# A change to a kernel

A Trainium2 kernel in raw Bass. Each change is traced through the code before it is run; then its result is given, and at the end why.

## The inputs

From the reference program:

~~~python
D_MODEL = 1024
BATCH = 1
SEQ = 1024
DEPTH = 1
GLA_HEADS = 4
GLA_DK = 64
GLA_DV = 128
GLA_KEY_W = GLA_HEADS * GLA_DK
GLA_VAL_W = GLA_HEADS * GLA_DV
GLA_GATE_RANK = 16
GLA_GATE_NORMALIZER = 16.0
GLA_CHUNK = 64
POOL_GROUPS = 4
POOL_WINDOWS = (2, 4, 8, 16)
POOL_W = D_MODEL // 2
POOL_GW = POOL_W // POOL_GROUPS
IN_WIDTHS = (GLA_KEY_W, GLA_KEY_W, GLA_VAL_W, GLA_VAL_W, GLA_GATE_RANK, POOL_W, D_MODEL, D_MODEL)
D_IN = sum(IN_WIDTHS)
N_GROUPS = 4
EXPERTS_PER_GROUP = 8
N_EXPERTS = N_GROUPS * EXPERTS_PER_GROUP
TOP_K_IN_GROUP = 2
D_EXPERT = 256
MOE_BLOCK = 128
NORM_EPS = 1e-6
MIX_WIDTH = D_MODEL
CONV_WIDTH = MIX_WIDTH // 2
ATTN_HEADS = 8
HEAD_DIM = (MIX_WIDTH - CONV_WIDTH) // ATTN_HEADS
ATTN_WIDTH = ATTN_HEADS * HEAD_DIM
CONV_K = 3
DILATED_CONFIGS = ((128, 1), (512, 4), (2048, 16))
Q_BLOCK = 128
NUM_BUCKETS = 32
MAX_DISTANCE = 1024
EPS = 1e-6
NEG = -1e30
_drawn_inputs = setup_inputs
def setup_inputs(seed=0):
    out = dict(first_inputs(seed))
    for name, value in second_inputs(seed + 1).items():
        if name != "x":
            out[name + "_2"] = value
    return out
def setup_inputs(seed=0):
    import zlib
    import numpy as np
    out = dict(_drawn_inputs(seed))
    spreads = {}
    factors = {'b_router_group': 7.763,
     'b_router_expert': 3.416,
     'conv_b_2': 8.0,
     'q_norm_w_2': 8.0,
     'k_norm_w_2': 8.0,
     'rel_bias_2': 3.091}
    for name, (base, spread) in spreads.items():
        noise = np.random.default_rng([zlib.crc32(name.encode()), seed]).standard_normal(out[name].shape)
        drawn = base * np.exp(spread * noise) if base else spread * noise
        out[name] = __import__('jax').numpy.asarray(drawn.astype(out[name].dtype))
    for name, factor in factors.items():
        out[name] = (out[name] * factor).astype(out[name].dtype)
    return out
~~~

## The kernel

This version passes the check below. Parts that the changes do not touch are left out, as marked.

~~~python
import numpy as np
import concourse.bass as bass
from concourse import mybir
F32 = mybir.dt.float32
F32R = mybir.dt.float32r
BF16 = mybir.dt.bfloat16
I32 = mybir.dt.int32
U32 = mybir.dt.uint32
ALU = mybir.AluOpType
ACTF = mybir.ActivationFunctionType
AX_X = mybir.AxisListType.X
P = 128
T = 1024
D = 1024
# ... lines 15 to 18 left out
NE = 32
# ... lines 20 to 23 left out
KB = 1024
NU = 64
# ... lines 26 to 30 left out
    same = (p[:, None] // 64) == (p[None, :] // 64)
# ... lines 32 to 43 left out
    order = ["ident", "cumtri", "blk", "upper", "ones", "inv", "iota", "base", "tok"]
    at, n = {}, 0
    for k in order:
        at[k] = (n, c[k].shape[1])
# ... lines 48 to 79 left out
class Tile:
    def __init__(self, k, name, pieces, slot, raw, hi, lo, after):
        tag = "_".join(str(x) for x in name)
        self.name, self.pieces, self.sem, self.after = name, pieces, f"w{slot}", after
# ... lines 84 to 87 left out
class Kernel:
# ... lines 89 to 93 left out
        self.ps = nc.alloc_psum_tensor("ps", [P, 8, 512], F32)
        self.banks, self.had, self.holder = {}, {}, [None] * 8
        self.nbank, self.kept = 0, set()
# ... lines 97 to 104 left out
    def sb(self, name, shape, dt, off):
        return self.nc.alloc_sbuf_tensor_at(name, shape, dt, offset=self.base + off)
# ... lines 107 to 111 left out
    def hit(self, name, key=None, step=1):
        if name not in self.count:
            self.count[name] = Count(self.nc, name, step)
        c = self.count[name]
        c.n += step
        if self.dry:
            c.value[key] = c.n
        assert key is None or c.value[key] == c.n, (name, key)
        return c.sem, step
    def dma(self, name, key=None):
        return self.hit(name, key, 16)
    def at(self, name, key=None):
        if self.dry:
            return None, 0
        return self.count[name].sem, self.count[name].value[key]
# ... lines 127 to 150 left out
    def add_tile(self, name, pieces, slot, raw, hi, lo, after=None):
        self.tile[name] = Tile(self, name, pieces, slot, raw, hi, lo, after)
# ... lines 153 to 155 left out
def part_views(k, name, places):
    first = min(places)
# ... lines 158 to 161 left out
def constants_and_vectors(k):
    sb = k.sb
# ... lines 164 to 179 left out
    k.sgd = k.dram("sgd", [2 * D, T])
    k.h2d = k.dram("h2d", [T, D])
    k.y2d = k.dram("y2d", [2 * T, D])
    k.gad = k.dram("gad", [8, NGA + NGB])
    k.x1d = k.dram("x1d", [T, D])
    k.x2d = k.dram("x2d", [T, D])
# ... lines 186 to 188 left out
def block_one(k):
    sb, a = k.sb, k.a
# ... lines 191 to 202 left out
    k.xt = [sb(f"xt{i}", [P, D], F32, 143 * KB + i * 4 * KB) for i in range(NT)]
    k.xs = [sb(f"xs{i}", [P, D], F32, 175 * KB + i * 4 * KB) for i in range(2)]
    k.g1b = sb("g1b", [P, D], F32, 183 * KB)
    k.jk = [sb(f"jk{i}", [P, D], F32, 87 * KB + i * 4 * KB) for i in range(2)]
# ... lines 207 to 227 left out
    for i, p in enumerate(pieces):
        here = k.sb("wA_second", [P, 8, 256], F32, 119 * KB) if i == 1 else raw[0]
        k.add_tile(("A", i), p, 1 if i == 1 else 0, here, hi[i % 2], lo[i % 2], ("full", ends[i - 2]) if i >= 2 else None)
# ... lines 231 to 238 left out
    raw = [k.sb(f"wO_raw{i}", [P, 8, 256], F32, x * KB) for i, x in enumerate((87, 79))]
    hi, lo = (part_views(k, f"wO_{n}", [x * KB for x in at]) for n, at in (("hi", (111, 47, 95, 63)), ("lo", (119, 55, 103, 71))))
    after = [("full", ends[19])] + [("full", ends[20])] * 3
    for i in range(4):
        k.add_tile(("O", i), col_tile(a["w_out"], 256 * i), 1 - i % 2, raw[i % 2], hi[i], lo[i], after[i])
    k.x1 = sb("x1", [P, NT, D], F32, 15 * KB)
    k.h2 = [sb(f"h2{i}", [P, D], F32, 79 * KB + i * 4 * KB) for i in range(2)]
    k.h2T = [sb(f"h2T{i}", [P, KC, P], F32, 87 * KB + i * 4 * KB) for i in range(2)]
    k.g2b = sb("g2b", [P, D], F32, 201 * KB)
# ... lines 248 to 306 left out
def w_view(kind, w):
    if kind == "d":
        return w.rearrange("(p j) (q n) -> p (j q) n", j=2, n=256)
    return w.rearrange("(p k) n -> p k n", p=P)
def e_used(name):
    kind, e = name
    return ("e_used", ("u" if kind == "g" else kind, e))
# ... lines 314 to 317 left out
def experts(k):
    sb, a = k.sb, k.a
    order = [("g", 0), ("u", 0), ("g", 1), ("u", 1)]
    for e in range(NE):
        if e + 2 < NE:
            order += [("g", e + 2), ("u", e + 2)]
        order.append(("d", e))
    k.worder = order
# ... lines 326 to 337 stand in the diff
    k.olo_w = [k.elo[4], k.elo[0], k.sb("wE_lo_o", [P, 8, 256], F32R, 135 * KB)]
    k.splits, n = [], 5
    for e in range(NE + 1):
        mine = []
        for _ in range(3):
            if n < len(order) and n - 5 <= (k.wat["g", e + 1] if e + 1 < NE else len(order)):
                mine.append(n)
                n += 1
        k.splits.append(mine)
# ... lines 347 to 355 stand in the diff
    pieces = []
    for c in range(4):
        for o1, o2 in ((0, 1024), (512, 1536)):
            pieces.append([(0, 8, 0, 128, w2[:, o1 + c * P:o1 + (c + 1) * P].rearrange("(k p) n -> p k n", p=P)),
# ... lines 360 to 364 left out
    ends += [("qk", 2 * j + 1) for j in range(4)] + [("vz", max(c, 1), 7) for c in range(4)]
    k.b_ends = ends
    raw = [k.sb(f"wB_raw{i}", [P, 8, 256], F32, x * KB) for i, x in enumerate((193, 169))]
    hi, lo = (part_views(k, f"wB_{n}", [x * KB for x in at]) for n, at in (("hi", (143, 159, 175)), ("lo", (151, 185, 183, 167))))
    for i, p in enumerate(pieces):
        r = 1 if i % 2 and 3 <= i < 12 else 0
        place = {0: (2, 2), 1: (1, 3), 12: (0, 0), 13: (1, 3)}.get(i, (i % 2, i % 2))
        free = {0: None, 1: ("full", ("vz", 1, 7)), 2: ("full", ("vz", 1, 7)), 3: ("full", ends[1]), 12: e_used(order[-5]),
# ... lines 373 to 379 stand in the diff
            slot, here = 3 - 2 * r, raw[r]
        k.add_tile(("B", i), p, slot, here, hi[place[0]], lo[place[1]], e_used(order[-3]) if i == 0 else free)
    k.xr = [sb(f"xr{i}", [P, D], F32, x * KB) for i, x in enumerate((31, 35, 39, 43, 67, 71, 191, 195))]
    k.yg = [[sb(f"yg{j}{i}", [P, D], F32, 15 * KB + (2 * (1 - i) + j) * 4 * KB) for i in range(2)] for j in range(2)]
    k.hs = [sb(f"hs{i}", [P, D], F32, 47 * KB + i * 4 * KB) for i in range(2)]
    k.ug = [sb(f"ug{i}", [P, D], F32, 59 * KB + i * 4 * KB) for i in range(2)]
# ... lines 386 to 404 left out
    k.vs = [sb(f"vs{i}", [P, 256], F32, o) for i, o in enumerate((203 * KB, 204 * KB, 12032, 13056))]
    k.tb = [sb(f"tbias{h}", [P, 736], F32, 49 * KB + h * 2944) for h in range(8)]
    k.edge = sb("edge", [P, 8, 64], F32, 72 * KB)
    k.kr = [sb(f"kr{m}", [P, 4, T // 4], F32, x * KB) for m, x in enumerate((74, 79, 185, 189))]
# ... lines 409 to 424 left out
    k.yc1 = [sb(f"yc1{x}", [P, 4, P], F32R, at * KB) for x, at in enumerate((141, 167))]
    raw = [k.sb(f"wC_raw{i}", [P, 8, 256], F32, x * KB) for i, x in enumerate((15, 63))]
    hi, lo = (part_views(k, f"wC_{n}", [x * KB for x in at]) for n, at in (("hi", (83, 193, 159)), ("lo", (91, 175, 101))))
    for i in range(4):
        r = 1 if i == 2 else 0
        k.add_tile(("C", i), col_tile(k.a["w_out_2"], 256 * i), 2 * r, raw[r], hi[i % 3], lo[i % 3],
# ... lines 431 to 433 left out
def load_tile(k, sp, name):
    t = k.tile[name]
    for j, (k0, k1, c0, c1, src) in enumerate(t.pieces):
        sp.dma_start(t.raw[:, k0:k1, c0:c1], src).then_inc(*k.dma(t.sem, (name, j)))
def round_tile(k, act, name):
# ... lines 439 to 442 left out
    act.activation(t.hi[:, 0:t.kk, 0:t.cc], t.raw[:, 0:t.kk, 0:t.cc], ACTF.Copy).then_inc(*k.hit("w_hi", name))
# ... lines 444 to 447 left out
def rest_tile(k, dve, name):
    t = k.tile[name]
    dve.wait_ge(*k.at("w_hi", name))
    dve.tensor_tensor(t.lo[:, 0:t.kk, 0:t.cc], t.raw[:, 0:t.kk, 0:t.cc], t.hi[:, 0:t.kk, 0:t.cc],
                      ALU.subtract).then_inc(*k.hit("w_lo", name))
def product_channels(k, pe, key, name, c0, X, nk, k0=0, parts=((0, 512), (512, 512))):
    t, bk = k.tile[name], k.bank(key, 2)
    for c in range(nk):
        for j, (x, y) in enumerate(((t.hi, X[0]), (t.hi, X[1]), (t.lo, X[0]))):
# ... lines 457 to 460 left out
def product_tokens(k, pe, key, name, lhs, order=tuple(range(KC)), parts=(0, KC)):
    t, bk = k.tile[name], k.bank(key, 1)
    for n in range(*parts):
        c = order[n]
        for j, (x, w) in enumerate(TERMS):
# ... lines 466 to 468 left out
def product_pair(k, pe, key, names, lhs, order=tuple(range(KC)), parts=(0, KC)):
    bk = k.bank(key, 1)
    t, u = (k.tile[x] for x in names)
    for n in range(*parts):
        c = order[n]
        for j, (x, w) in enumerate(TERMS):
# ... lines 475 to 486 left out
def tensor_norm1(k, pe):
# ... lines 488 to 495 left out
    def values(c, i):
# ... lines 497 to 500 left out
        pe.wait_ge(*k.at("w_lo", ("A", c)))
# ... lines 502 to 508 left out
    def first_values(i):
# ... lines 510 to 513 left out
        for j, (x, w) in enumerate(((0, 0), (1, 0), (0, 1))):
# ... lines 515 to 519 left out
            else:
                pe.wait_ge(*k.at("w_lo", ("A", 0)))
# ... lines 522 to 529 left out
    tensor_idle(k, pe, "first", 3)
# ... lines 531 to 552 left out
def tensor_project(k, pe):
# ... lines 554 to 557 left out
    for tile in range(2):
        pe.wait_ge(*k.at("w_lo", ("A", 2 + tile)))
        for m in range(2):
            channels(("u", 2 * tile + m), 2 + tile, m)
    pe.wait_ge(*k.at("w_lo", ("A", 4)))
    channels(("al",), 4, 0)
    for j, name in enumerate("qk"):
        pe.wait_ge(*k.at("w_lo", ("A", 5 + j)))
        for m in range(2):
            channels((name, m), 5 + j, m)
    for c in range(8):
        pe.wait_ge(*k.at("w_lo", ("A", 7 + c)))
# ... lines 570 to 607 left out
def tensor_states(k, pe, c4):
    if c4 == 0:
        pe.wait_ge(*k.at("act_emptied", ("kk", 1)))
        pe.wait_ge(*k.at("act_emptied", ("v", 1, 7)))
# ... lines 612 to 624 left out
def tensor_gla(k, pe):
    def rows(c, i):
        key = ("r", c, i)
        if i == 0:
            pe.wait_ge(*k.at("w_lo", ("A", 15 + c)))
# ... lines 630 to 706 left out
def last_half(name, h):
    return (name, 7) if h else (name, 7, "first")
def tensor_branches(k, pe):
    k.nbank = 2
    for tt in range(4):
        name = ("A", 17 + tt)
        pe.wait_ge(*k.at("w_lo", name))
# ... lines 714 to 734 left out
def tensor_out(k, pe):
    def out_proj(i, tt, parts=(0, KC)):
        key = ("op", i, tt)
        if parts[0] == 0:
            for n in ((1, 2) if tt == 2 else (tt,)):
                pe.wait_ge(*k.at("w_lo", ("O", n)))
# ... lines 741 to 757 left out
    k.kept = set(keep)
# ... lines 759 to 770 left out
    def turn(i, first, last):
        key = ("h2", i) if first == 0 else ("h2_last",)
        bk = k.bank(key, 2 if first == 0 else 1)
# ... lines 774 to 776 left out
        for c in range(first, last):
            ins = pe.transpose(k.ps[:, bk + (c // 4 if first == 0 else 0), (c % 4) * P:(c % 4 + 1) * P], k.h2[i % 2][:, c * P:(c + 1) * P], k.ident)
        ins.then_inc(*k.hit("full", key))
    def logits(i, first=0, last=KC):
        if first == 0:
# ... lines 782 to 784 left out
            pe.wait_ge(*k.at("act_emptied", ("h2", i)))
        for c in range(first, last):
            if i == NT - 1 and c == 6:
                pe.wait_ge(*k.at("act_emptied", ("h2_last",)))
# ... lines 789 to 820 left out
    k.kept = set()
# ... lines 822 to 828 left out
    return (0, 256) if g.offset < u.offset else (256, 0)
def tensor_up(k, pe, q, one, other, first, last):
    for c in range(first, last):
        for j, (x, w) in enumerate(TERMS):
# ... lines 833 to 840 stand in the diff
def tensor_turn_act(k, pe, q):
    v = k.sgm[q][:].rearrange("p (f j) -> p j f", j=2)
    for j in range(2):
        ins = pe.transpose(k.ps[:, 4, j * P:(j + 1) * P], v[:, j, :], k.ident)
# ... lines 845 to 847 left out
def tensor_down(k, pe, q, parts, b=5, halves=(0, 1)):
    wv = [x[:].rearrange("p (j h q) n -> p j h (q n)", j=2, h=2) for x in parts]
    for half in halves:
        for f in range(2):
            for j, (x, w) in enumerate(TERMS):
                ins = pe.matmul(k.ps[:, b + half, :], k.aT[q][x][:, f, :], wv[w][:, f, half, :],
                                start=(f == 0 and j == 0), stop=(f == 1 and j == 2))
    return ins
def tensor_experts(k, pe):
# ... lines 857 to 861 left out
    def first_up(one, other):
        for j, (x, w) in enumerate(TERMS):
            if j == 1:
                pe.wait_ge(*k.at("w_lo", ("u", 0)))
# ... lines 866 to 870 left out
    def up(e):
# ... lines 872 to 874 left out
        pe.wait_ge(*k.at("w_lo", g.name))
# ... lines 876 to 880 left out
        pe.wait_ge(*k.at("w_lo", u.name))
# ... lines 882 to 893 left out
    def down(e):
# ... lines 895 to 898 left out
        elif e > 0:
            pe.wait_ge(*k.at("ya_first", e - 2 if e == NE - 1 else e - 1))
        pe.wait_ge(*k.at("w_lo", t.name))
# ... lines 902 to 942 left out
def tensor_last_norm(k, pe):
# ... lines 944 to 952 left out
    def values(i, parts):
        names, key = (("B", 12), ("B", 13)), ("vz", 1, i)
        if parts[0] == 0:
            pe.wait_ge(*k.at("dve_emptied", ("hs", i)))
            for name in names:
                pe.wait_ge(*k.at("w_lo", name))
# ... lines 959 to 961 left out
    def first_values():
        names, key = (("B", 12), ("B", 13)), ("vz", 1, 0)
# ... lines 964 to 967 left out
        for name in names:
            pe.wait_ge(*k.at("w_lo", name))
        pe.wait_ge(*k.at("hi_made", ("hs_hi", 0)))
        for j, (x, w) in enumerate(TERMS):
# ... lines 972 to 983 left out
    for i in range(1, NT):
# ... lines 985 to 987 left out
        values(i, (4, 8)).then_inc(*k.hit("full", ("vz", 1, i)))
def tensor_project2(k, pe):
    for n in range(8):
        pe.wait_ge(*k.at("w_lo", ("B", n)))
# ... lines 992 to 1006 left out
    for j in range(8):
        name, key = ("B", 8 + j // 2), ("qk", j)
        k.put(key, 2 * (j % 3), 2)
        for t in k.emptied(key):
            pe.wait_ge(*t)
        pe.wait_ge(*k.at("w_lo", name))
# ... lines 1013 to 1019 stand in the diff
        for i in range(NT):
            if c == 2 and i == 2:
                means(7)
            if c == 2 and i == 6:
# ... lines 1024 to 1029 stand in the diff
                pe.wait_ge(*t)
            product_tokens(k, pe, key, name, lambda x, d: k.H2[x][:, d, i * P:(i + 1) * P]).then_inc(*k.hit("full", key))
    k.kept = set()
def tensor_head_scores(k, pe, u):
# ... lines 1034 to 1036 left out
    blk, ch = k.units[u][0], k.units[u][1] // 2
# ... lines 1038 to 1045 left out
    for r in range(4):
        for side, (p0, s, qv) in enumerate(sides):
# ... lines 1048 to 1056 left out
def tensor_attention(k, pe):
    ps = k.ps
# ... lines 1059 to 1067 left out
        blk, h = k.units[u]
# ... lines 1069 to 1086 left out
    for i in range(NT):
        pe.wait_ge(*k.at("act_emptied", ("vz", 3, i)))
    turn(0)
    for u in range(2, NU + 6, 2):
        if u < NU:
            tensor_head_scores(k, pe, u)
        if 2 < u < NU + 2:
            turn(u - 2)
        if 3 <= u < NU + 3:
            out(u - 3)
        if 2 <= u < NU + 2:
            turn(u - 1)
            if u == NU:
                k.holder, k.nbank = [None] * 8, 0
                tensor_final_first(k, pe, 0, (0, 4))
            out(u - 2)
        if u == NU:
            tensor_final_first(k, pe, 1, (0, 4))
        if 12 <= u < NU and u % 8 == 4:
# ... lines 1106 to 1114 left out
def tensor_final_first(k, pe, i, parts):
    key, bk = ("f", 0, i), k.bank(("f", 0, i), 1)
    if parts[0] == 0:
        banks = [("biased", NU - 4), ("biased", NU - 3), ("biased", NU - 1), ("PT_dve", NU - 2), ("PT_act", NU - 1), ("at_lo", 6), ("at_lo", 7), ("biased", NU - 1)]
        pe.wait_ge(*k.at("w_lo", ("C", 0)))
# ... lines 1120 to 1124 left out
    for n in range(*parts):
        c = FINAL_ORDER[n]
        for j, (x, w) in enumerate(TERMS):
# ... lines 1128 to 1130 left out
def tensor_final(k, pe):
# ... lines 1132 to 1135 left out
    for tt in (2, 3):
        for n in ((1, 2) if tt == 2 else (tt,)):
            pe.wait_ge(*k.at("w_lo", ("C", n)))
# ... lines 1139 to 1147 left out
def scalar_norm1(k, act):
# ... lines 1149 to 1161 left out
    def high(i):
        act.wait_ge(*k.at("full", ("x", i)))
        bk = k.bank(("x", i))
        act.activation(k.hhi[:, :, i * P:(i + 1) * P], k.ps[:, bk:bk + 2, :].rearrange("p b (k t) -> p (b k) t", t=P),
                       ACTF.Copy).then_inc(*k.hit("hi_made", ("h_hi", i)))
    def value(c, i):
        key = ("v", c, i)
        act.wait_ge(*k.at("full", key))
        act.activation(k.vt[:, i, c * 256:c * 256 + 256], k.ps[:, k.bank(key), 0:256], ACTF.Copy).then_inc(*k.hit("act_emptied", key))
    def both_values(i):
        key = ("v", 1, i)
        act.wait_ge(*k.at("full", key))
        act.activation(k.vt[:, i, :], k.ps[:, k.bank(key), :], ACTF.Copy).then_inc(*k.hit("act_emptied", key))
# ... lines 1175 to 1204 left out
def scalar_project(k, act):
# ... lines 1206 to 1209 left out
    for tile in range(2):
        round_tile(k, act, ("A", tile + 3))
        for m in range(2):
            g = 2 * tile + m
            act.activation(k.uT[g][:, 16:16 + T], pair(("u", g)), ACTF.Copy).then_inc(*k.hit("act_emptied", ("u", g)))
    for tile in (5, 6, 7):
        round_tile(k, act, ("A", tile))
    for c in range(8):
        round_tile(k, act, ("A", 8 + c))
        for m in range(2):
            j = 2 * c + m
            src = pair(("gate", j))
            if j >= 2:
                act.wait_ge(*k.at(f"sg{j % 2}_out", j - 2))
            act.activation(k.stage[j % 2][:], src, ACTF.Sigmoid).then_inc(*k.hit("act_emptied", ("gate", j)))
# ... lines 1225 to 1232 left out
def scalar_pre_decay(k, act, hf):
# ... lines 1234 to 1239 left out
    act.activation(k.a_[:], bps, ACTF.Exp, scale=-1.0 / 16).then_inc(*k.hit("act_emptied", ("b", hf)))
def scalar_pre_keys(k, act, hf):
    act.wait_ge(*k.at("full", ("kk", hf)))
    kb = k.bank(("kk", hf))
    act.activation(flat(k.kend[:, 4 * hf:4 * hf + 4]), flat(k.ps[:, kb:kb + 2, :]), ACTF.Copy).then_inc(*k.hit("act_emptied", ("kk", hf)))
def scalar_gla(k, act):
    def rows(c, i):
# ... lines 1247 to 1253 left out
        act.activation(dst, src, ACTF.Silu).then_inc(*k.hit("act_emptied", key))
# ... lines 1255 to 1275 left out
    for g in range(4):
# ... lines 1277 to 1281 left out
        act.activation(k.mhi[:, g, :], flat(k.ps[:, bk:bk + 2, :]), ACTF.Copy, scale=k.vecs[:, g:g + 1]).then_inc(*k.hit("hi_made", ("m_hi", g)))
def scalar_split_o(k, act, i):
    act.wait_ge(*k.at("full", ("ot", i)))
    src = k.ps[:, k.bank(("ot", i)), :].rearrange("p (h t) -> p h t", h=4)
    act.activation(k.ohi[:, :, i * P:(i + 1) * P], src, ACTF.Copy).then_inc(*k.hit("hi_made", ("o_hi", i)))
def scalar_branches(k, act):
    act.wait_ge(*k.at("dve_emptied", ("pm", 3)))
    for tt in range(4):
# ... lines 1290 to 1293 left out
        for mm in range(2):
            m = 2 * tt + mm
            if m < 7:
                act.wait_ge(*k.at("merged", ("merged", m)))
                act.activation(merged_at(k, 0, m), by_halves(k.sg[0][m % 2][:]), ACTF.Copy).then_inc(*k.hit("hi_made", ("merged_hi", m)))
    for h in range(2):
        act.wait_ge(*k.at("merged", last_half("merged", h)))
        t = slice(512 * h, 512 * h + 512)
        act.activation(k.gg[:, 2 * h, 7, :], k.sg[0][1][:, t], ACTF.Copy).then_inc(*k.hit("hi_made", last_half("merged_hi", h)))
def scalar_out(k, act):
    def square(i, c0, c1, scale, to, key):
        if i >= 2:
            act.wait_ge(*k.at("logits", i - 2))
        act.wait_ge(*k.at("dve_emptied", ("op", i, 3 if c1 == D else 2)))
        act.activation(flat(k.h2T[i % 2][:])[:, c0:c1], k.x1[:, i, c0:c1], ACTF.Square, scale=scale,
                       accum_out=k.stat[:, to:to + 1]).then_inc(*k.hit("squared", key))
    def turned(i):
# ... lines 1311 to 1313 left out
        act.activation(k.h2T[i % 2][:, 0:n], flat(k.ps[:, bk:bk + 2, :]).rearrange("p (k t) -> p k t", t=P)[:, 0:n],
                       ACTF.Copy).then_inc(*k.hit("act_emptied", ("h2", i)))
# ... lines 1316 to 1318 left out
    def scaled(i):
# ... lines 1320 to 1322 left out
        act.activation(k.h2[i % 2][:], k.h2[i % 2][:], ACTF.Copy, scale=k.stat[:, 48 + i:49 + i]).then_inc(*k.hit("rows_scaled", ("h2_scaled", i)))
    for i in range(1, 4):
        round_tile(k, act, ("O", i))
    for i in range(NT - 1):
# ... lines 1327 to 1329 left out
        square(i, 0, D, 1.0, 48 + i, ("h2_squared", i))
        root(i)
        if i == 3:
            round_tile(k, act, k.worder[0])
        if i == 5:
            round_tile(k, act, k.worder[1])
# ... lines 1336 to 1340 left out
    square(i, 768, D, 1.0 / 32, 49 + i, ("h2_squared", i))
    act.wait_ge(*k.at("full", ("h2_last",)))
    act.wait_ge(*k.at("squared", ("h2_squared", i)))
    act.activation(k.h2T[i % 2][:, 6:8], k.ps[:, k.bank(("h2_last",)), 256:512].rearrange("p (k t) -> p k t", t=P),
                   ACTF.Copy).then_inc(*k.hit("act_emptied", ("h2_last",)))
    root(i)
    scaled(i)
def scalar_experts(k, act):
    def turned(e):
# ... lines 1350 to 1353 left out
        act.activation(k.xT[q][0][:], k.ps[:, 0:2, :].rearrange("p b (k t) -> p (b k) t", t=P), ACTF.Copy).then_inc(*k.hit("xT_hi", e))
    def gate(e):
# ... lines 1356 to 1360 left out
        act.activation(k.sgm[q][:], k.ps[:, 2 + q, c0:c0 + 256], ACTF.Silu).then_inc(*k.hit("silu", e))
    def act_turned(e):
        q = e % 2
        act.wait_ge(*k.at("act_turned", e))
        if e >= 2:
# ... lines 1366 to 1382 stand in the diff
    act.activation(k.gx[:], k.gx[:], ACTF.Exp).then_inc(*k.hit("route_scalar", "group_exp"))
    act.activation(k.w12[:, 1, :], k.w12[:, 1, :], ACTF.Exp).then_inc(*k.hit("route_scalar", "expert_exp"))
    turned(0)
    turned(1)
    round_tile(k, act, k.worder[4])
    gate(0)
    for e in range(NE - 1):
        for j, n in enumerate(k.splits[e]):
            if j == len(k.splits[e]) - 1 and e + 2 < NE:
                turned(e + 2)
            round_tile(k, act, k.worder[n])
# ... lines 1394 to 1403 left out
def scalar_overflow(k, act, j):
    if j == 0:
        results_out(k, act)
    for s in range(3):
        act.wait_ge(*k.at(f"o_w{s}_in", j))
        act.activation(k.ohi_w[s][:], k.oraw[s % 2][:], ACTF.Copy).then_inc(*k.hit("o_scalar", ("o_w_hi", (j, s))))
    act.wait_ge(*k.at("o_tensor", ("o_turned", j)))
    act.activation(k.xT[0][0][:], k.ps[:, 0:2, :].rearrange("p b (k t) -> p (b k) t", t=P), ACTF.Copy).then_inc(*k.hit("o_scalar", ("o_xT_hi", j)))
    act.wait_ge(*k.at("o_tensor", ("o_up", j)))
    act.activation(k.sgm[0][:], k.ps[:, 2, 0:256], ACTF.Silu).then_inc(*k.hit("o_scalar", ("o_silu", j)))
    act.wait_ge(*k.at("o_tensor", ("o_act_turned", j)))
    act.activation(k.aT[0][0][:], k.ps[:, 4, 0:256].rearrange("p (j t) -> p j t", j=2), ACTF.Copy).then_inc(*k.hit("o_scalar", ("o_aT_hi", j)))
    act.wait_ge(*k.at("o_tensor", ("o_down", j)))
    act.activation(k.ya[0][:, 0:512], k.ps[:, 5, :], ACTF.Copy).then_inc(*k.hit("o_scalar", ("o_ya_first", j)))
    act.wait_ge(*k.at("o_ya_out", j))
def scalar_last_norm(k, act):
# ... lines 1420 to 1430 left out
    def scaled(i):
# ... lines 1432 to 1436 left out
        act.activation(k.hs[i % 2][:], k.xr[i][:], ACTF.Copy, scale=k.stat[:, 65 + 2 * i:66 + 2 * i]).then_inc(*k.hit("scaled", ("hs_scaled", i)))
    def turned(i):
        act.wait_ge(*k.at("full", ("hs", i)))
        bk = k.bank(("hs", i))
        act.activation(k.khi[:, :, i * P:(i + 1) * P], k.ps[:, bk:bk + 2, :].rearrange("p b (k t) -> p (b k) t", t=P),
                       ACTF.Copy).then_inc(*k.hit("hi_made", ("hs_hi", i)))
# ... lines 1443 to 1461 left out
def take_tokens(k, act, c, i, n):
    key, c0 = (("vz", 1, i), 256 * c) if c < 2 else (("vz", c, i), 0)
    if n >= 4:
        act.wait_ge(*k.at(f"vz{n % 4}_out", n - 4))
    act.wait_ge(*k.at("full", key))
    act.activation(k.vs[n % 4][:], k.ps[:, k.bank(key), c0:c0 + 256], ACTF.Copy if c < 2 else ACTF.Silu).then_inc(*k.hit("act_emptied", ("vz", c, i)))
def qk_placed(k, n):
    return k.at("conv_vector", ("qk_placed", n)) if n < 4 else k.at("dve_emptied", ("qk", n))
def scalar_project2(k, act):
# ... lines 1471 to 1476 left out
    for c in range(4):
# ... lines 1478 to 1480 left out
        act.activation(k.ub[:], pair(("c", 4 * c)), ACTF.Copy).then_inc(*k.hit("act_emptied", ("c", 4 * c)))
# ... lines 1482 to 1485 left out
        act.activation(k.sz[:], src, ACTF.Silu).then_inc(*k.hit("act_emptied", ("c", 4 * c + 3)))
# ... lines 1487 to 1489 left out
        act.activation(k.yh[:], k.cz[:], ACTF.Copy).then_inc(*k.hit("hi_made", ("yc_hi", c)))
    def root(n):
# ... lines 1492 to 1494 left out
        act.activation(k.rs[:], src, ACTF.Ln, bias=k.vecs[:, 23:24]).then_inc(*k.hit("act_emptied", ("ms", n)))
        act.wait_ge(*k.at("act_emptied", ("ms", n)))
        act.activation(k.rs[:], k.rs[:], ACTF.Exp, scale=-0.5).then_inc(*k.hit("qk_root", n))
    for j in range(8):
# ... lines 1499 to 1507 left out
        act.activation(k.sqh[:], k.sq[:], ACTF.Copy).then_inc(*k.hit("square_hi", j))
# ... lines 1509 to 1528 left out
def scalar_attention(k, act):
    act.wait_ge(*k.at("full", ("vz", 3, 7)))
    act.wait_ge(*k.at("dve_emptied", ("qk", 7)))
    for m in (1, 3):
        act.activation(k.kr[m][:], every_fourth(k, m), ACTF.Copy).then_inc(*k.hit("act_sorted", m))
    t = k.tile["C", 0]
    for u in range(NU + 6):
        if 2 <= u < NU:
            scalar_exp(k, act, u)
        n = u - 2
        if 0 <= n < NU and n % 2:
# ... lines 1540 to 1542 left out
            act.activation(k.PT[n % 4][:], k.ps[:, 3 + n % 2, :], ACTF.Copy).then_inc(*k.hit("PT_act", n))
        if 48 <= u < 56:
            if u == 48:
                act.wait_ge(*k.at(t.sem, (t.name, 0)))
            act.activation(t.hi[:, u - 48:u - 47], t.raw[:, u - 48:u - 47], ACTF.Copy).then_inc(*k.hit("wc_hi", u - 48))
        if u == NU + 2:
            act.wait_ge(*k.at("attended", NU - 1))
            round_tile(k, act, ("C", 1))
        if u >= 13 and (u - 13) % 8 == 0:
# ... lines 1552 to 1555 left out
            for c in range(4):
                act.activation(hi[:, c], src[:, c], ACTF.Copy).then_inc(*k.hit("hi_made", ("at_hi", (blk, c))))
# ... lines 1558 to 1600 left out
def vector_pool_sums(k, dve, g):
# ... lines 1602 to 1605 left out
    dve.wait_ge(*k.at("act_emptied", ("u", g)))
# ... lines 1607 to 1662 left out
def vector_pre_decay(k, dve, hf):
# ... lines 1664 to 1676 left out
    dve.wait_ge(*k.at("act_emptied", ("b", hf)))
# ... lines 1678 to 1701 left out
def vector_gla(k, dve):
    def gain(i):
        dve.wait_ge(*k.at("act_emptied", ("r", 1, i)))
        if i < 2 or i == NT - 1:
            dve.wait_ge(*k.at("act_emptied", ("r", 0, i)))
# ... lines 1707 to 1787 left out
def vector_out(k, dve):
# ... lines 1789 to 1803 left out
    def gained(i, c0, c1, key):
        if i >= 2 and c0 == 0:
            dve.wait_ge(*k.at(f"h2d{i % 2}_out", i - 2))
        if i == 0 and c0 == 0:
            dve.wait_ge(*k.at("router_in", 2))
        dve.wait_ge(*k.at("dve_emptied", ("op", i, 3 if c1 == D else 2)))
        dve.tensor_tensor(k.h2[i % 2][:, c0:c1], k.x1[:, i, c0:c1], k.g2b[:, c0:c1], ALU.mult).then_inc(*k.hit("gained", (key, i)))
    def inverse(i):
# ... lines 1812 to 1818 left out
        else:
            rstd(k, dve, s, 1.0 / D, ("h2_inverse", i))
    for i in range(NT):
# ... lines 1822 to 1826 left out
        gained(i, 768, D, "h2_gained")
# ... lines 1828 to 1833 left out
        if i == 4 or i == 6:
            rest_tile(k, dve, k.worder[i // 2 - 2])
# ... lines 1836 to 1951 left out
def vector_experts(k, dve):
# ... lines 1953 to 1960 left out
    def gate(e):
# ... lines 1962 to 1964 left out
        dve.tensor_tensor(k.sgm[q][:], k.sgm[q][:], k.ps[:, 2 + q, c0:c0 + 256], ALU.mult).then_inc(*k.hit("gated", e))
    def act_turned(e):
        q = e % 2
        dve.wait_ge(*k.at("aT_hi", e))
        dve.tensor_tensor(k.aT[q][1][:], k.ps[:, 4, 0:256].rearrange("p (j t) -> p j t", j=2), k.aT[q][0][:],
                          ALU.subtract).then_inc(*k.hit("aT_lo", e))
    def down_last():
# ... lines 1972 to 1978 stand in the diff
    rest_tile(k, dve, k.worder[3])
    turned(1)
    rest_tile(k, dve, k.worder[4])
    gate(0)
    for e in range(NE - 1):
        for j, n in enumerate(k.splits[e]):
# ... lines 1985 to 1990 left out
            rest_tile(k, dve, k.worder[n])
# ... lines 1992 to 2006 left out
    dve.wait_ge(*k.at("asked", NE - 1))
    rest_tile(k, dve, ("B", 12))
    rest_tile(k, dve, ("B", 13))
def vector_overflow(k, dve, j):
# ... lines 2011 to 2020 left out
    dve.tensor_tensor(k.sgm[0][:], k.sgm[0][:], k.ps[:, 2, 256:512], ALU.mult).then_inc(*k.hit("o_vector", ("o_gated", j)))
    dve.wait_ge(*k.at("o_scalar", ("o_aT_hi", j)))
    dve.tensor_tensor(k.aT[0][1][:], k.ps[:, 4, 0:256].rearrange("p (j t) -> p j t", j=2), k.aT[0][0][:],
                      ALU.subtract).then_inc(*k.hit("o_vector", ("o_aT_lo", j)))
    dve.wait_ge(*k.at("o_tensor", ("o_down", j)))
    dve.tensor_copy(k.ya[0][:, 512:1024], k.ps[:, 6, :]).then_inc(*k.hit("o_vector", ("o_ya_second", j)))
    dve.wait_ge(*k.at("o_ya_out", j))
def vector_last_norm(k, dve):
# ... lines 2029 to 2031 left out
    def first(i):
# ... lines 2033 to 2062 left out
    first(0)
    second(0)
    norms(0)
    first(1)
    second(1)
    for i in range(NT):
# ... lines 2069 to 2071 left out
        if i + 2 < NT:
            first(i + 2)
# ... lines 2074 to 2078 left out
def vector_project2(k, dve):
# ... lines 2080 to 2090 left out
    dve.tensor_copy(k.blkr[:], k.cs("blk")).then_inc(*k.hit("vector_step"))
# ... lines 2092 to 2094 left out
    for c in range(4):
# ... lines 2096 to 2098 left out
        dve.wait_ge(*k.at("act_emptied", ("c", 4 * c)))
# ... lines 2100 to 2110 left out
        dve.wait_ge(*k.at("act_emptied", ("c", 4 * c + 3)))
# ... lines 2112 to 2155 left out
def vector_attention(k, dve):
    def V(ins):
        ins.then_inc(*k.hit("vector_step"))
        dve.wait_ge(*k.newest("vector_step"))
    ps, tb = k.ps, k.tb
    t = k.tile["C", 0]
# ... lines 2162 to 2168 stand in the diff
        if u < NU:
            blk, h = k.units[u]
            sl = u % 4
            if blk == 1:
# ... lines 2173 to 2182 left out
        if 0 <= n < NU and n % 2 == 0:
# ... lines 2184 to 2188 left out
        if 0 <= n < NU and n % 8 == 7:
# ... lines 2190 to 2198 left out
        if 49 <= u <= 56:
            c = u - 49
            dve.wait_ge(*k.at("wc_hi", c))
            ins = dve.tensor_tensor(t.lo[:, c:c + 1], t.raw[:, c:c + 1], t.hi[:, c:c + 1], ALU.subtract)
            if c == 7:
                ins.then_inc(*k.hit("w_lo", t.name))
# ... lines 2205 to 2212 stand in the diff
            dve.wait_ge(*k.at("hi_made", ("at_hi", (blk, 3))))
            for c in range(4):
                ins = dve.tensor_tensor(lo[:, c], src[:, c], hi[:, c].bitcast(F32), ALU.subtract)
            ins.then_inc(*k.hit("at_lo", blk))
def final_results(k):
    return [(0, i) for i in range(NT)] + [(tt, i) for i in range(NT) for tt in (1, 2)] + [(3, i) for i in range(NT)]
def vector_final(k, dve):
    rest_tile(k, dve, ("C", 2))
    for n, (tt, i) in enumerate(final_results(k)):
# ... lines 2222 to 2234 left out
def gpsimd_first(k, pool):
# ... lines 2236 to 2238 left out
    for j in range(16):
        pool.wait_ge(*k.at("act_emptied", ("gate", j)))
        pool.dma_start(k.sgd[j * P:(j + 1) * P, :], k.stage[j % 2][:]).then_inc(*k.dma(f"sg{j % 2}_out", j))
def gpsimd_gather(k, pool, s, rows, asked=None):
    return pool.indirect_dma_start(k.xg[s][:], None, k.h2d, bass.IndirectOffsetOnAxis(rows, 0), bounds_check=T - 1, oob_is_err=False,
                                   engine_sem=asked)
def gpsimd_scatter(k, pool, q, block, asked=None):
    return pool.indirect_dma_start(k.y2d, bass.IndirectOffsetOnAxis(k.rowy[:, block:block + 1], 0), k.ya[q][:], None,
                                   bounds_check=2 * T - 1, oob_is_err=False, engine_sem=asked)
def gpsimd_experts(k, pool):
    def gather(e):
        pool.wait_ge(*k.at("xg_turned", e - 3))
        gpsimd_gather(k, pool, e % 3, k.rowi[:, e:e + 1]).then_inc(*k.dma(f"xg{e % 3}_in", e))
    def scatter(e):
# ... lines 2253 to 2259 stand in the diff
    for i in (6, 7):
        pool.wait_ge(*k.at(f"h2d{i % 2}_out", i))
    pool.wait_ge(*k.at("rows_vector", "gather_rows"))
    pool.wait_ge(*k.at("xg_empty", 2))
    for e in range(3):
        gpsimd_gather(k, pool, e, k.rowi[:, e:e + 1], k.hit("asked", e)[0] if e < 2 else None).then_inc(*k.dma(f"xg{e}_in", e))
# ... lines 2266 to 2275 left out
def gpsimd_overflow(k, pool, j):
# ... lines 2277 to 2281 left out
    gpsimd_scatter(k, pool, 0, NE + j).then_inc(*k.dma("o_ya_out", j))
    pool.wait_ge(*k.at("o_ya_out", j))
def store_tokens(k, pool, c, i, n):
    pool.wait_ge(*k.at("act_emptied", ("vz", c, i)))
    dst = (k.vd if c < 2 else k.zd)[i * P:(i + 1) * P, (c % 2) * 256:(c % 2) * 256 + 256]
    pool.dma_start(dst, k.vs[n % 4][:]).then_inc(*k.dma(f"vz{n % 4}_out", n))
def gpsimd_second(k, pool):
# ... lines 2289 to 2299 left out
    pool.wait_ge(*k.at("full", ("vz", 3, 7)))
    for blk in range(8):
# ... lines 2302 to 2305 left out
    for n, (tt, i) in enumerate(final_results(k)):
# ... lines 2307 to 2311 left out
def sync_first(k, sp):
# ... lines 2313 to 2317 left out
    load_tile(k, sp, ("A", 0))
    rows(2)
    load_tile(k, sp, ("A", 1))
    for i in range(3, NT):
        rows(i)
    for j, (dst, src) in enumerate(((k.oh, a["c_onehot"]), (k.ex, a["c_extra"]), (k.rb2, a["rel_bias_2"]))):
        sp.dma_start(dst[:], src).then_inc(*k.dma("relin_in", j))
    sp.wait_ge(*k.at("w_lo", ("A", 0)))
    load_tile(k, sp, ("A", 2))
# ... lines 2327 to 2337 left out
    for j, (dst, src) in enumerate(small):
        sp.dma_start(dst, src, allow_slow_non_contiguous=j in (3, 4, 5, 10)).then_inc(*k.dma("small_in", j))
    for i in range(3, 19):
        sp.wait_ge(*k.at("w_lo", ("A", i - 1)))
        load_tile(k, sp, ("A", i))
def sync_branches(k, sp):
# ... lines 2344 to 2354 left out
    load_tile(k, sp, ("O", 0))
    sp.wait_ge(*k.at("w_lo", ("A", 18)))
    load_tile(k, sp, ("A", 19))
    gates(2)
    gates(3)
    sp.wait_ge(*k.at("w_lo", ("A", 19)))
    load_tile(k, sp, ("A", 20))
    gates(4)
    gates(5)
    sp.wait_ge(*k.at("w_lo", ("A", 20)))
    load_tile(k, sp, ("O", 1))
    gates(6)
    sp.wait_ge(*k.at("w_lo", ("O", 0)))
    load_tile(k, sp, ("O", 2))
# ... lines 2369 to 2372 left out
    sp.wait_ge(*k.at("w_lo", ("O", 1)))
    load_tile(k, sp, ("O", 3))
    sp.wait_ge(*k.at("lo_made", ("merged_lo", 7)))
    sp.dma_start(k.wr[:], k.a["w_router"].rearrange("(k p) n -> p k n", p=P)).then_inc(*k.dma("router_in", 0))
    sp.dma_start(k.brb[:], k.a["b_router"].partition_broadcast(P)).then_inc(*k.dma("router_in", 1))
    sp.dma_start(k.g2b[:], k.a["norm2_g"].partition_broadcast(P)).then_inc(*k.dma("router_in", 2))
    for i in range(NT):
        if i > 0:
# ... lines 2381 to 2387 stand in the diff
            load_tile(k, sp, k.worder[0])
        if i in (4, 5):
            sp.wait_ge(*k.at("full", ("op", 3, 3)))
            load_tile(k, sp, k.worder[i + 1])
        if i in (3, 5, 6):
            early_tile(k, sp, (i - 2) // 2)
def tokens_out(k, sp, i):
    sp.wait_ge(*k.at("rows_scaled", ("h2_scaled", i)))
    sp.dma_start(k.h2d[i * P:(i + 1) * P, :], k.h2[i % 2][:]).then_inc(*k.dma(f"h2d{i % 2}_out", i))
def early_tile(k, sp, j):
# ... lines 2398 to 2400 left out
    load_tile(k, sp, k.worder[1 + j])
def sync_experts(k, sp):
    load_tile(k, sp, k.worder[7])
    tokens_out(k, sp, NT - 1)
    early_tile(k, sp, 3)
    sp.wait_ge(*k.at("logits", NT - 1))
# ... lines 2407 to 2414 stand in the diff
    sp.wait_ge(*k.at("w_lo", ("u", NE - 1)))
    sum_load(k, sp, 0)
def sum_load(k, sp, i):
    sp.dma_start(k.xr[i][:], k.x1d[i * P:(i + 1) * P, :]).then_inc(*k.dma(f"x{i}", "sum"))
def sync_overflow(k, sp, j):
    if j == 0:
        sp.wait_ge(*k.at("w_lo", ("B", 13)))
        sp.wait_ge(*k.at("o_tables", "slots_known"))
    ereg = k.nc.values_load(k.ovi[0:1, j:j + 1], engines=(sp.engine,), min_val=0, max_val=NE - 1) if not k.dry else 0
    for s, kind in enumerate("gud"):
        if s == 2:
            sp.wait_ge(*k.at("o_vector", ("o_w_lo", (j, 0))))
        w = k.wsrc[kind][bass.ds(ereg, 1), :, :].rearrange("o d n -> (o d) n")
        sp.dma_start(k.oraw[s % 2][:], w_view(kind, w)).then_inc(*k.dma(f"o_w{s}_in", j))
    sp.wait_ge(*k.at("o_ya_out", j))
def sync_second(k, sp):
# ... lines 2431 to 2436 left out
    sp.wait_ge(*k.at("w_lo", ("B", 13)))
# ... lines 2438 to 2440 left out
    for i in range(NT):
# ... lines 2442 to 2447 left out
        if i == 6:
# ... lines 2449 to 2451 left out
            load_tile(k, sp, ("B", 0))
# ... lines 2453 to 2455 left out
    load_tile(k, sp, ("B", 1))
    sp.wait_ge(*k.at("w_lo", ("B", 1)))
    load_tile(k, sp, ("B", 2))
    sp.wait_ge(*k.at("full", k.b_ends[1]))
    load_tile(k, sp, ("B", 3))
    for i in (4, 5):
        sp.wait_ge(*k.at(f"x{i}", "x2"))
    for n in range(4, 12):
        sp.wait_ge(*k.at("w_lo", ("B", n - 2)))
        load_tile(k, sp, ("B", n))
# ... lines 2466 to 2468 left out
    for n in (14, 15):
        sp.wait_ge(*k.at("w_lo", ("B", 10 if n == 14 else 14)))
        load_tile(k, sp, ("B", n))
    sp.wait_ge(*k.at("full", k.b_ends[11]))
    sp.wait_ge(*k.at("dve_emptied", ("qk", 7)))
    for q in range(4):
        sp.wait_ge(*k.at(f"vz{q}_out", 12 + q))
# ... lines 2476 to 2482 left out
    sp.wait_ge(*k.at("full", ("vz", 3, 7)))
    for q in range(4):
        sp.wait_ge(*k.at(f"vz{q}_out", 28 + q))
# ... lines 2486 to 2497 left out
    for u in range(NU + 5):
        if u == 40:
            sp.wait_ge(*k.at("scored", 31))
            load_tile(k, sp, ("C", 0))
        if u == 58:
            sp.wait_ge(*k.at("w_lo", ("C", 0)))
            load_tile(k, sp, ("C", 1))
        if u == NU - 1:
            sp.wait_ge(*k.at("biased", u))
            y_load(1)
            load_tile(k, sp, ("C", 2))
# ... lines 2509 to 2516 left out
    sp.wait_ge(*k.at("attended", NU - 1))
    x3_load(0)
    x3_load(1)
    sp.wait_ge(*k.at("w_lo", ("C", 1)))
    load_tile(k, sp, ("C", 3))
# ... lines 2522 to 2592 left out
    pe, act, dve, pool, sp = nc.tensor, nc.scalar, nc.vector, nc.gpsimd, nc.sync
# ... lines 2594 to 2622 left out
    at, table, mask, onehot, extra = constants()
# ... lines 2624 to 2644 left out
    at, arr = arrays_of({k: np.asarray(v) for k, v in inputs.items()})
# ... lines 2646 to 2649 left out
~~~

## The check

Each version is built for the chip and then run in the instruction-level simulator with its race detector on. The run must end, and the outputs must be finite and agree with the reference within bounds. A version can fail by a data race, a semaphore race, a deadlock, NaN or inf, wrong values, a read of memory that it has not written, or a refusal by the build. The simulator fills memory that was never written with NaN and refuses most reads of bytes that still belong to an earlier tile. The race detector takes semaphore waits and drains, with what follows from them, as order. Queue order serves between TensorE's matmuls and transposes, except in the row-tile case below; on another engine it does not order a compute instruction's write after an earlier compute instruction's read, whatever the distance. It also counts as data races, when nothing orders them, two engines on one PSUM bank and 32-partition quadrant, reads included; two matmuls from different row tiles of one tiling mode into one bank and quadrant; and two Pool instructions in which different Q7 cores both read or both write the same 16 partitions, the cores being counted from each operand's start partition. A wait on an engine's compute instruction covers its earlier compute instructions. Most reads of SBUF or PSUM bytes last written under another tensor's name are refused, padding included.

## Change 1, to the kernel above

~~~diff
--- before.py
+++ after.py
@@ -326,12 +326,12 @@
     k.wat = {x: i for i, x in enumerate(order)}
     k.wsrc = {"g": a["w_exp_gate"], "u": a["w_exp_up"], "d": a["w_exp_down"]}
     slots = [111 * KB, 143 * KB, 159 * KB, 175 * KB, 95 * KB]
-    k.eraw = [sb(f"wE_raw{i}", [P, 8, 256], F32, x * KB) for i, x in enumerate((15, 23, 31, 39, 127, 135, 67, 87))]
+    k.eraw = [sb(f"wE_raw{i}", [P, 8, 256], F32, x * KB) for i, x in enumerate((15, 23, 31, 39, 127, 135, 67, 87, 79))]
     k.ehi, k.elo = part_views(k, "wE_hi", slots), part_views(k, "wE_lo", [x + 8 * KB for x in slots])
     land = k.sb("wE_first", [P, 8, 256], F32, slots[0] + 8 * KB)
     for i, (kind, e) in enumerate(order):
         free = e_used(order[i - 5]) if i >= 5 else ("full", {0: ("op", NT - 1, 0), 1: ("op", 3, 3)}.get(i, ("op", NT - 1, 3)))
-        k.add_tile((kind, e), [(0, 8, 0, 256, w_view(kind, k.wsrc[kind][e]))], (i - 1) % 8 if i else "first", k.eraw[(i - 1) % 8] if i else land,
+        k.add_tile((kind, e), [(0, 8, 0, 256, w_view(kind, k.wsrc[kind][e]))], (i - 1) % 9 if i else "first", k.eraw[(i - 1) % 9] if i else land,
                    k.ehi[i % 5], k.elo[i % 5], free)
     k.oraw = [k.eraw[6], k.eraw[7]]
     k.ohi_w = [k.ehi[4], k.ehi[0], k.sb("wE_hi_o", [P, 8, 256], F32R, 127 * KB)]
@@ -347,9 +347,9 @@
     assert n == len(order)
     k.xg = [sb(f"xg{i}", [P, D], F32, 47 * KB + i * 4 * KB) for i in range(3)]
     k.xT = [[sb(f"xT{x}{i}", [P, KC, P], F32R, (59, 191)[i] * KB + x * 4 * KB) for x in range(2)] for i in range(2)]
-    k.ya = [sb(f"ya{i}", [P, D], F32, x * KB) for i, x in enumerate((199, 203, 75))]
-    k.sgm = [sb(f"sgm{i}", [P, 256], F32, 79 * KB + i * KB) for i in range(2)]
-    k.aT = [[sb(f"aT{x}{i}", [P, 2, P], F32R, 81 * KB + (2 * i + x) * KB) for x in range(2)] for i in range(2)]
+    k.ya = [sb(f"ya{i}", [P, D], F32, x * KB) for i, x in enumerate((199, 203, 47))]
+    k.sgm = [sb(f"sgm{i}", [P, 256], F32, 12032 + i * KB) for i in range(2)]
+    k.aT = [[sb(f"aT{x}{i}", [P, 2, P], F32R, 75 * KB + (2 * i + x) * KB) for x in range(2)] for i in range(2)]
 def block_two(k):
     sb, w2, order = k.sb, k.a["w_in_2"], k.worder
     k.gfb = sb("gfb", [P, D], F32, 55 * KB)
@@ -373,7 +373,7 @@
                 13: e_used(order[-4]), 14: ("full", ends[10]), 15: ("full", ends[11])}.get(i, ("full", ends[i - 2]))
         if i in (12, 13):
             n = len(order) - 1 + (12, 13).index(i)
-            slot, here = n % 8, k.eraw[n % 8]
+            slot, here = n % 9, k.eraw[n % 9]
         elif i == 0:
             slot, here = 2, k.eraw[2]
         else:
@@ -833,8 +833,10 @@
             ins = pe.matmul(k.ps[:, 2 + q, :].rearrange("p (a n) -> p a n", a=2), k.xT[q][x][:, c, :], both(one[w], other[w], c),
                             start=(c == 0 and j == 0), stop=(c == KC - 1 and j == 2))
     return ins
+def ya_of(e):
+    return 2 if e == NE - 1 else e % 2
 def ya_out(e):
-    return f"ya{e % 3}_out"
+    return f"ya{ya_of(e)}_out"
 def results_out(k, eng):
     for e in range(NE - 3, NE):
         eng.wait_ge(*k.at(ya_out(e), e))
@@ -1013,7 +1015,7 @@
         product_channels(k, pe, key, name, (j % 2) * P, k.H2, KC).then_inc(*k.hit("full", key))
         if j > 0:
             means(j - 1)
-    k.nbank, k.kept = 4, {0, 1, 2, 3, 6, 7}
+    k.nbank, k.kept = 4, {2, 3, 6, 7}
     for c in range(2, 4):
         name = ("B", 12 + c)
         pe.wait_ge(*k.at("w_lo", name))
@@ -1024,6 +1026,7 @@
                 k.kept = {0, 1}
             if c == 3 and i == 6:
                 pe.wait_ge(*k.at("dve_emptied", ("qk", 7)))
+                pe.wait_ge(*k.at("act_emptied", ("vz", 2, 3)))
                 tensor_head_scores(k, pe, 0)
             key = ("vz", c, i)
             for t in k.bank(key, 1) * 0 or k.emptied(key):
@@ -1366,17 +1369,16 @@
             act.wait_ge(*k.at("e_used", ("d", e - 2)))
         act.activation(k.aT[q][0][:], k.ps[:, 4, 0:256].rearrange("p (j t) -> p j t", j=2), ACTF.Copy).then_inc(*k.hit("aT_hi", e))
     def down(e):
-        q = e % 3
+        q = ya_of(e)
         act.wait_ge(*k.at("e_used", ("d", e)))
-        if e >= 3:
-            act.wait_ge(*k.at(ya_out(e - 3), e - 3))
+        if e >= 2:
+            act.wait_ge(*k.at(ya_out(e - 2), e - 2))
         b = down_bank(e)
         act.activation(k.ya[q][:], k.ps[:, b:b + 2, :].rearrange("p b n -> p (b n)"), ACTF.Copy).then_inc(*k.hit("ya_first", e))
     def down_last():
         e = NE - 1
         act.wait_ge(*k.at("down_half"))
-        act.wait_ge(*k.at(ya_out(e - 3), e - 3))
-        act.activation(k.ya[e % 3][:, 0:512], k.ps[:, 5, :], ACTF.Copy).then_inc(*k.hit("ya_first", e))
+        act.activation(k.ya[ya_of(e)][:, 0:512], k.ps[:, 5, :], ACTF.Copy).then_inc(*k.hit("ya_first", e))
     for n in (2, 3):
         round_tile(k, act, k.worder[n])
     act.wait_ge(*k.at("route_vector", ("routed", NT - 1)))
@@ -1972,7 +1974,7 @@
         e = NE - 1
         dve.wait_ge(*k.at("e_used", ("d", e)))
         dve.wait_ge(*k.at("ya_first", e))
-        dve.tensor_copy(k.ya[e % 3][:, 512:1024], k.ps[:, 6, :]).then_inc(*k.hit("ya_second", e))
+        dve.tensor_copy(k.ya[ya_of(e)][:, 512:1024], k.ps[:, 6, :]).then_inc(*k.hit("ya_second", e))
     dve.wait_ge(*k.at("asked", 1))
     rest_tile(k, dve, k.worder[2])
     turned(0)
@@ -2162,7 +2164,7 @@
     dve.wait_ge(*k.at("full", k.b_ends[14]))
     dve.memset(k.va[0:64, 0, :], 0.0).then_inc(*k.hit("vector_made", "va_first"))
     dve.memset(k.va8[64:128, :], 0.0).then_inc(*k.hit("vector_made", "va_zero"))
-    for u in range(NU + 6):
+    for u in range(NU + 8):
         if u == 2:
             dve.wait_ge(*k.at("full", ("vz", 3, 7)))
             dve.tensor_copy(k.kr[2][:], every_fourth(k, 2)).then_inc(*k.hit("dve_sorted", 2))
@@ -2205,8 +2207,8 @@
         if u == NU + 4:
             dve.wait_ge(*k.at("attended", NU - 1))
             rest_tile(k, dve, ("C", 1))
-        if u >= 13 and (u - 13) % 8 == 0:
-            blk = (u - 13) // 8
+        if u >= 15 and (u - 15) % 8 == 0:
+            blk = (u - 15) // 8
             src = ps[:, 5 + blk % 2, :].rearrange("p (c r j) -> p c r j", c=4, r=4)
             hi = k.ath[:, :, blk * P:(blk + 1) * P].rearrange("p c (j r) -> p c r j", r=4)
             lo = k.atl[:, :, blk * P:(blk + 1) * P].rearrange("p c (j r) -> p c r j", r=4)
@@ -2253,7 +2255,7 @@
         pool.wait_ge(*k.at("ya_first", e))
         if e == NE - 1:
             pool.wait_ge(*k.at("ya_second", e))
-        gpsimd_scatter(k, pool, e % 3, e, k.hit("asked", e)[0] if e == NE - 1 else None).then_inc(*k.dma(ya_out(e), e))
+        gpsimd_scatter(k, pool, ya_of(e), e, k.hit("asked", e)[0] if e == NE - 1 else None).then_inc(*k.dma(ya_out(e), e))
     pool.wait_ge(*k.at("full", ("op", NT - 1, 2)))
     for e in range(3):
         pool.memset(k.xg[e][:], 0.0).then_inc(*k.hit("xg_empty", e))
@@ -2381,7 +2383,7 @@
             tokens_out(k, sp, i - 1)
         if i == NT - 1:
             sp.wait_ge(*k.at("w_lo", k.worder[1]))
-            load_tile(k, sp, k.worder[9])
+            load_tile(k, sp, k.worder[10])
         sp.wait_ge(*k.at("dve_emptied", ("op", i, 3)))
         sp.dma_start(k.x1d[i * P:(i + 1) * P, :], k.x1[:, i, :]).then_inc(*k.dma(f"x{i}", "x1"))
         if i == 0:
@@ -2407,8 +2409,11 @@
     load_tile(k, sp, k.worder[8])
     sp.wait_ge(*k.at("xg0_in", 0))
     names = k.worder + [("B", 12), ("B", 13)]
-    for n in range(10, len(names)):
-        sp.wait_ge(*k.at("w_lo", names[n - 8]))
+    for i in (6, 7):
+        sp.wait_ge(*k.at(f"h2d{i % 2}_out", i))
+    load_tile(k, sp, k.worder[9])
+    for n in range(11, len(names)):
+        sp.wait_ge(*k.at("w_lo", names[n - 9]))
         load_tile(k, sp, names[n])
     sp.wait_ge(*k.at("xT_lo", NE - 3))
     sp.dma_start(k.gfb[:], k.a["norm_f_g"].partition_broadcast(P)).then_inc(*k.dma("gfb_in"))
~~~

### Trace

1. The diff, hunk by hunk.
   - Hunk 1: `k.eraw` gains a ninth buffer at 79 KB. Expert tiles use slot and buffer `(i - 1) % 9` instead of `% 8`.
   - Hunk 2: `ya[2]` moves from 75 to 47 KB, `sgm` to bytes 12032 and 13056, and `aT` to 75..79 KB.
   - Hunk 3: `("B", 12)` and `("B", 13)` use `n % 9`.
   - Hunk 4: `ya_of(e)` gives `e % 2`, or 2 for expert 31. It selects the `ya*_out` semaphores.
   - Hunk 5: `k.kept` loses banks 0 and 1.
   - Hunk 6: a wait on `("vz", 2, 3)` is added before `tensor_head_scores(k, pe, 0)`.
   - Hunks 7, 8, 11: ScalarE, VectorE and Pool use `ya_of`. The reuse distance becomes 2, and `down_last` loses its wait.
   - Hunks 9, 10: the VectorE attention loop runs to `NU + 8`, with block splits at `u >= 15`.
   - Hunk 12: the early load becomes `worder[10]`.
   - Hunk 13: `worder[9]` loads after `h2d` 6 and 7, and the loop starts at 11 with distance 9.

2. Space around the new buffer. `aT` is four 1 KB pieces at 75, 76, 77 and 78 KB, ending at 79. `eraw[8]` is 8*256*4 = 8 KB, so 79..87 KB, and `eraw[7]` starts at 87. These do not meet each other. `sgm` ends at 12032 + 2048 = 14080 bytes, below 15 KB. The same bytes are later `vs[2]` and `vs[3]`. What block one keeps there is left out, so nothing is concluded about that.

3. Does loading `worder[9]` into 79..87 KB hit `h2[0]` and `h2[1]`? These occupy 79..83 and 83..87 KB, and PE transposes and the `h2d` stores read them. SP first runs `sp.wait_ge(*k.at("logits", NT - 1))`, which follows the last transposes, and then waits on `h2d{i % 2}_out` for 6 and 7. The Trainium skill (DMA page) says the full completion increment means that the data has landed. Both readers have finished, so this load is safe.

4. First reuse of the slots. `worder[10]` has (10-1)%9 = 0, at 15 KB, and is loaded after `w_lo` of `worder[1]`, whose slot is also 0. That is the place and guard that `worder[9]` had. In the loop, n = 11 is slot 1 and waits on `names[2]`, slot 1. A middle trip, n = 50, is slot 4 and waits on 41, slot 4. The last trips, n = 96 and 97, are `("B", 12)` and `("B", 13)`: 95%9 = 5 and 96%9 = 6, waiting on 87 (86%9 = 5) and 88 (87%9 = 6). The ring itself is consistent.

5. The overflow buffers against the moved B tiles. B13 raw is now `eraw[6]` at 67 KB, which is `oraw[0]`. B12 raw is `eraw[5]` at 135 KB, which is `olo_w[2]`. `sync_overflow` starts with `sp.wait_ge(*k.at("w_lo", ("B", 13)))`, and B12's rest precedes B13's on VectorE, so both raw buffers are spent before the overflow loads. `xr[4]` and `xr[5]` at 67 and 71 KB are loaded in `sync_second`, whose printed lines also wait for that `w_lo`.

6. Which other accesses share bytes with the ring? `xr[0]` is at 31 KB, 4 KB long: the first half of `eraw[2]` (31..39 KB). It is loaded at the end of `sync_experts`:
   `sp.wait_ge(*k.at("w_lo", ("u", NE - 1)))`
   `sum_load(k, sp, 0)`
   The question is who uses `eraw[2]` last. The order list has 4 entries, then three per e for e = 0..29, then two more, 96 in all. Its tail is g31 = 91, u31 = 92, d29 = 93, d30 = 94, d31 = 95.

7. Under the old modulus, slot 2 means (i-1)%8 = 2, whose last i is 91, g31. The `w_lo` of u31 came after g31's on VectorE, so the guard covered it. Under the new one, (i-1)%9 = 2 gives i = 3, 12, ..., 84, 93. The last user is 93, d29, since (93-1)%9 = 92%9 = 2. The guard names 92, one tile too early.

8. Does some other wait of SP cover d29's rounding? `k.splits` starts at 5. e = 0 takes 5, 6, 7. e = 1 takes 8, 9, because 10-5 = 5 exceeds `wat["g", 2]` = 4. e = 2 takes 10, 11, 12, and from there e takes 3e+4..3e+6. So e = 29 takes 91, 92, 93: u31 and d29 are rounded one after the other, d29 last. SP's loop reaches only `names[88]`, and `xT_lo` of 29 belongs to an iteration before 93 is rounded (`turned(e + 2)` at e = 27). Nothing printed between the guard and `sum_load` mentions `("d", 29)`.

9. The accesses that collide are these. DMA n = 93 writes `eraw[2]` with completion on `w2`. ScalarE reads `t.raw` in `round_tile`, and VectorE reads `t.raw` in `rest_tile` after `w_hi`. The `sum_load(0)` DMA writes 31..35 KB of the same partitions after u31's `w_lo` only. Can SP's queue order save the DMA pair? The Trainium skill's DMA page says that two DMAs on one engine are not ordered for writing, so not even that write-write pair is ordered. The reads by ScalarE and VectorE come later still: VectorE reaches d29's subtraction only after signalling u31's `w_lo`, which is the very event that releases SP. No wait orders that read before the DMA's write, on any schedule.

10. `ya`: evens 0..30 use `ya0`, odds to 29 use `ya1`, and 31 uses `ya2`. `down(e)` waits on the scatter of e-2, same buffer. `ya2` shares 47..51 KB with `xg[0]`, last gathered for e = 30. It is written after `down_half`, which follows PE's turn of 30, so expert work is ordered. Whether the overflow's gather into that region waits on scatter 31 lies in omitted lines.

11. Attention: the last split is u = 71, (71-15)//8 = 7, and `range(NU + 8)` ends at 71, so all 8 blocks are produced. Block 6 comes at u = 63, with bank 5 + 6%2 = 5. The freed banks 0 and 1 in `tensor_project2` gain a wait on `act_emptied` for `("vz", 2, 3)` before head scores; the bank rotation is partly omitted, so it stays open without changing the finding.

12. Weighing: the certain fault is `sum_load(0)` over `eraw[2]` while d29's raw tile is still to be rounded. It is present on every schedule. Depending on timing the bytes may also be read under the wrong name or give wrong values, but the unordered DMA write against the VectorE read is the form expected first. The overflow gather and the PSUM banks rank below as merely open. The forecast is a data race.

Verdict before the run: it fails with a data race (chance of passing: 4 in 100).

### Result

The version failed with a data race.

~~~text
RaceCondition: Single-core race (core 0)
WRITE(xr0_206) without proper synchronization with prior op WRITE(wE_raw2_173) that updates w2 to 176, but this WRITE only waited on w2 >= 160. Both are SDMA packets (numbered per (queue, engine) ring, over the whole run, in the order their producers registered them): prior is packets on HWDGE queue of SP (qSPDynamicHW) engines 0,1,2,3,4,5,6,7,8,9,10,11,12,13,14,15 (#189 on engine 0); current is packets on HWDGE queue of SP (qSPDynamicHW) engines 0,1,2,3,4,5,6,7,8,9,10,11,12,13,14,15 (#195 on engine 0): same ring (engine 0), but no packet from #189 up to (not including) #195 carries DMB or WB, [cut]
Prior Instruction I-8887 :  SP DMACopy wait:S[w_lo]>=110 out=[dt.float32@wE_raw2_173_set:[[2048, 128], [1, 2048]]] in=[dt.float32@in_w_exp_down_set+7602176:[[2048, 128], [1, 2048]]] queue=qSPDynamicHW mode=Copy oob_is_err=True cce_op=AluOpType.bypass single_packet=False ant_dge_precooked=True  update:S[w2]+=16
Current Instruction I-8899 :  SP DMACopy wait:S[w_lo]>=118 out=[dt.float32@xr0_206_set:[[1024, 128], [1, 1024]]] in=[dt.float32@x1d_set:[[1024, 128], [1, 1024]]] queue=qSPDynamicHW mode=Copy oob_is_err=True cce_op=AluOpType.bypass single_packet=False ant_dge_precooked=True  update:S[x0]+=16
~~~

## Trying a fix

Steps 6 to 9 found it: `xr0` is the `sum_load` write, `w_lo` >= 118 is u31's, and d29 raises `w2` to 176. Slot 3 likewise now ends at d30 under `xr[2]`, `xr[3]`, and slot 6 at `("B", 13)` under `xr[4]`, `xr[5]`, so the last tile's wait serves.

~~~diff
--- before.py
+++ after.py
@@ -2418,5 +2418,5 @@
     sp.wait_ge(*k.at("xT_lo", NE - 3))
     sp.dma_start(k.gfb[:], k.a["norm_f_g"].partition_broadcast(P)).then_inc(*k.dma("gfb_in"))
-    sp.wait_ge(*k.at("w_lo", ("u", NE - 1)))
+    sp.wait_ge(*k.at("w_lo", ("B", 13)))
     sum_load(k, sp, 0)
 def sum_load(k, sp, i):
~~~

VectorE subtracts the ring's tiles in order, ending with `("B", 13)`, so its `w_lo` covers every raw load and both readers before any `xr` load. The new risk is a deadlock, but `sync_overflow` already waits there before its own loads, and `("B", 13)` is loaded earlier, so rounding it likely needs nothing later from SP. Faults in the moved PSUM banks or in `ya2` over `xg[0]` may still show, because left-out lines decide them. Chance of passing: 74 in 100.

The patched version passed the check.

The run confirms that the wait on `("B", 13)` cures the fault in the check; the patched version was not run on a chip. It adds more order than `xr[0]` needs: d29's `w_lo` is enough for its bytes. It gives up the overlap of that load with the rounding of d30, d31 and the two B tiles. Whether the later `xr` loads rely on this wait cannot be told: `sync_second` prints its own wait for `("B", 13)`, and lines around it are left out. No hunk was tested alone.

## Why change 1 failed

The deciding rule is that one queue does not order the writes of two DMAs; it comes from the message and from the Trainium skill's DMA page. Before the change slot 2 ended at `("g", 31)`, since 90 % 8 = 2, and its subtraction came before the guard's. A chip could be harmed too, through corrupted weights or `x1` rows (not run).

The trace in hindsight. The forecast of a data race was right. Step 7 decided it, with step 8 finding no other wait.

Step 12 is false in "the unordered DMA write against the VectorE read is the form expected first". The message names two DMA writes, the pair that step 9 had called unordered.

Step 3's "Both readers" is short by one: ScalarE's in-place scaling also reads `k.h2`. `tokens_out` waits for `rows_scaled`, so the closure stands.

Steps 2, 10 and 11 left doubts on omitted lines (`sgm`'s bytes, the overflow gather, the bank rotation). The patched version keeps those parts of the change and passed, which settles them for the check as far as its run exercised them.

To carry over. When a change alters the modulus of a buffer ring, recompute the last tile in every slot, and check that the waits before a later reuse of those bytes under another name still order that tile's load and its last reads first; here a wait for the `w_lo` of that tile or of a later one would do.
